# A change to a kernel

A Trainium2 kernel in Tile. Each change is traced through the code before it is run; then its result is given, and at the end why.

## The inputs

From the reference program:

~~~python
D_MODEL = 1024
BATCH = 1
SEQ = 512
DEPTH = 2
GRID_W = 64
CTX_LEN = 256
N_MIXERS = 2
N_ATTN_LAYERS = (DEPTH + N_MIXERS - 1) // N_MIXERS
N_RET_LAYERS = DEPTH // N_MIXERS
HEAD_DIM = 64
N_HEADS = D_MODEL // HEAD_DIM
N_KV_HEADS = N_HEADS // 4
GQA_GROUP = N_HEADS // N_KV_HEADS
WINDOW = 128
ATTN_BLOCK = 128
ATTN_PROJ = (N_HEADS + 2 * N_KV_HEADS) * HEAD_DIM
RET_HEADS = D_MODEL // 256
RET_QK_DIM = D_MODEL // RET_HEADS
RET_V_DIM = 2 * D_MODEL // RET_HEADS
RET_VWIDTH = 2 * D_MODEL
RET_CHUNK = 128
RET_PROJ = 2 * D_MODEL + 2 * RET_VWIDTH
D_FF = -(-8 * D_MODEL // (3 * 256)) * 256
ROPE_BASE = 10000.0
EPS = 1e-6
NEG_INF = -1e30
kernel_name = 'hybrid_swa_sink_retention_dit'
_drawn_inputs = setup_inputs
def setup_inputs(seed: int = 0) -> dict:
    key = jax.random.key(seed)
    ks = jax.random.split(key, 19)
    f32 = jnp.float32
    def nrm(k, shape, scale):
        return jax.random.normal(k, shape, f32) * scale
    gamma = 1.0 - 2.0 ** (-5.0 - np.arange(RET_HEADS))
    decay_init = jnp.asarray(np.log(gamma / (1.0 - gamma)), dtype=f32)
    return {
        'x': nrm(ks[0], (BATCH, SEQ, D_MODEL), 1.0),
        'c': nrm(ks[1], (BATCH, D_MODEL), 1.0),
        'ctx': nrm(ks[2], (BATCH, CTX_LEN, D_MODEL), 1.0),
        'c_ctx': nrm(ks[3], (D_MODEL,), 1.0),
        'ada_w': nrm(ks[4], (DEPTH, D_MODEL, 6 * D_MODEL), 0.5 * D_MODEL ** -0.5),
        'ada_b': nrm(ks[5], (DEPTH, 6 * D_MODEL), 0.02),
        'norm1_g': 1.0 + nrm(ks[6], (DEPTH, D_MODEL), 0.02),
        'norm2_g': 1.0 + nrm(ks[7], (DEPTH, D_MODEL), 0.02),
        'ffn_w_in': nrm(ks[8], (DEPTH, D_MODEL, 2 * D_FF), D_MODEL ** -0.5),
        'ffn_w_out': nrm(ks[9], (DEPTH, D_FF, D_MODEL), D_FF ** -0.5),
        'attn_w_qkv': nrm(ks[10], (N_ATTN_LAYERS, D_MODEL, ATTN_PROJ), D_MODEL ** -0.5),
        'attn_q_norm': 1.0 + nrm(ks[11], (N_ATTN_LAYERS, HEAD_DIM), 0.02),
        'attn_k_norm': 1.0 + nrm(ks[12], (N_ATTN_LAYERS, HEAD_DIM), 0.02),
        'attn_sink': nrm(ks[13], (N_ATTN_LAYERS, N_HEADS), 0.5),
        'attn_w_o': nrm(ks[14], (N_ATTN_LAYERS, N_HEADS * HEAD_DIM, D_MODEL), (N_HEADS * HEAD_DIM) ** -0.5),
        'ret_w_qkvg': nrm(ks[15], (N_RET_LAYERS, D_MODEL, RET_PROJ), D_MODEL ** -0.5),
        'ret_decay_logit': decay_init[None, None, :] + nrm(ks[16], (N_RET_LAYERS, 2, RET_HEADS), 0.01),
        'ret_gn_g': 1.0 + nrm(ks[17], (N_RET_LAYERS, RET_VWIDTH), 0.02),
        'ret_w_o': nrm(ks[18], (N_RET_LAYERS, RET_VWIDTH, D_MODEL), RET_VWIDTH ** -0.5),
    }
def setup_inputs(seed=0):
    import zlib
    import numpy as np
    out = dict(_drawn_inputs(seed))
    spreads = {}
    factors = {'norm1_g': 7.681,
     'norm2_g': 6.412,
     'attn_q_norm': 8.0,
     'attn_k_norm': 8.0,
     'attn_sink': 8.0,
     'ret_gn_g': 8.0}
    for name, (base, spread) in spreads.items():
        noise = np.random.default_rng([zlib.crc32(name.encode()), seed]).standard_normal(out[name].shape)
        drawn = base * np.exp(spread * noise) if base else spread * noise
        out[name] = jnp.asarray(drawn.astype(out[name].dtype))
    for name, factor in factors.items():
        out[name] = (out[name] * factor).astype(out[name].dtype)
    return out
~~~

## The kernel

This version passes the check below. Parts that the changes do not touch are left out, as marked.

~~~python
import math
from contextlib import ExitStack
import concourse.bass as bass
import concourse.tile as tile
from concourse import mybir
from concourse._compat import with_exitstack
F32 = mybir.dt.float32
F32R = mybir.dt.float32r
BF16 = mybir.dt.bfloat16
AF = mybir.ActivationFunctionType
ALU = mybir.AluOpType
P = 128
# ... lines 13 to 31 left out
HALVES = (slice(0, 256), slice(256, 512))
# ... lines 33 to 46 left out
def dit_kernel(ctx, tc, xT, cT, crow, small, consts, masks, tabs0, tabs1, jtab, adaQ, adaN, adaT, wst, wgu, wfo, wgu1, wfo1, out):
    nc = tc.nc
    mult, add, sub = ALU.mult, ALU.add, ALU.subtract
# ... lines 50 to 54 left out
    rp = ctx.enter_context(tc.tile_pool(name="rp", bufs=1, reuse_waits="tile"))
    psJ = ctx.enter_context(tc.tile_pool(name="psJ", bufs=1, reuse_waits="tile", space=PSUM))
    def T(pool, cols, tag, bufs, dt=F32):
# ... lines 58 to 80 left out
    def after(ins, others):
        for o in others if not by_hand[0] else ():
            tc.add_manual_dep(ins.ins, o.ins.name, order, reason="table set turn")
    def ln_exp_turn():
        pre = nc.scalar.preload_act_table_set("natural_log_exp_and_others")
        after(pre, turn["silu"])
        turn.update(pre=pre, lnexp=[], silu=[])
    def lnexp(*args, **kw):
        ins = nc.scalar.activation(*args, **kw)
        after(ins, [turn["pre"]])
        turn["lnexp"].append(ins)
        return ins
    def silu(out_, in_):
        ins = nc.scalar.activation(out_, in_, AF.Silu)
        after(ins, turn["silu"][:1] or turn["lnexp"])
# ... lines 96 to 106 left out
    def w_parts(pool, own=2):
        bufs = own
        if ring:
            pool, bufs = ring[wsel[0] % len(ring)], 2
        elif wsel[0] % (2 + own) < 2:
            pool, bufs = rp, 2
        wsel[0] += 1
        return T(pool, 1024, "whi", bufs, F32R), T(pool, 1024, "wlo", bufs, F32R)
    def next_w(pool, own=2, raw=None, behind=(), late=()):
        raw = raw or w_raw()
        w = w_parts(pool, own)
        after(split(raw, *w, behind), late)
# ... lines 119 to 128 left out
    def project_pair(ws, hs, os, between=None, at=2):
        for k in range(KT):
            for w, o in zip(ws, os):
# ... lines 132 to 134 left out
    def split(t, hi, lo, behind=()):
        after(nc.scalar.copy(hi, t), behind)
        return nc.vector.tensor_tensor(lo, t, hi, op=sub)
# ... lines 138 to 159 left out
    def neg_half_rstd(y, z, tot, count, behind=()):
        after(lnexp(y, tot, AF.Ln, scale=1.0 / count, bias=eps), behind)
        lnexp(y, y, AF.Exp, scale=-0.5)
        ins = nc.scalar.activation(z, y, AF.Square, scale=0.5 / math.sqrt(count))
# ... lines 164 to 173 left out
        ins = nc.scalar.activation(sq, t[:, c], AF.Square)
        eng.tensor_tensor(ssq[s][:, c], ssq[s][:, c], sq, op=add)
        return ins
    def rms(s, c=slice(None), bank=pj, behind=()):
# ... lines 178 to 180 left out
        after(nc.tensor.matmul(tot, ones, y, start=True, stop=True), behind)
        return neg_half_rstd(y, t_sq(n), tot, D)
    hpool = [None, None]
    def t_h(s):
        return T(hpool[s] or hpool[0], 512, ("h", "hc")[s], (16, 8)[s], F32R)
# ... lines 186 to 192 left out
    def modulate(l, s, which, k, res, h, c=slice(None), t=None, behind=()):
# ... lines 194 to 196 left out
        after(nc.vector.scalar_tensor_tensor(t, res[k][:, c], acol[l, s, which][:, k:k + 1], y, mult, mult), behind)
# ... lines 198 to 219 left out
    def ada_tile(l, part, d, streams, cr, behind, room, w=None):
        j = part * 8 + d
        w, res = ada_load(l, part, d, room) if w is None else w, []
        for s in streams:
# ... lines 224 to 227 left out
            after(res[-1], behind)
        return res
    junk_tag = ["y0"]
    A = ExitStack()
    psA = A.enter_context(tc.tile_pool(name="psA", bufs=1, reuse_waits="tile", space=PSUM))
    hpool[0] = A.enter_context(tc.tile_pool(name="hA", bufs=1, reuse_waits="tile", side="right"))
# ... lines 234 to 243 left out
    ccol = cond_columns(hpool[0])
    after(nc.scalar.preload_act_table_set("silu_and_others"), turn["lnexp"])
# ... lines 246 to 313 left out
    def split_low():
        i = lows.pop(0)
# ... lines 316 to 335 left out
    first_unit = [T(akv, 512, "k", 8) for _ in range(KT)]
# ... lines 337 to 341 left out
    kvv = [T(ps_v, 512, "kvv", 3) for _ in range(3)]
# ... lines 343 to 352 left out
    def hidden0(s, *ks, between=()):
        y, ts = ssq[s], []
        for k in ks:
            if s == 1 and k == 0:
                off_grid(hpool[0], 48)
            h[s].append(h_tiles(s))
            if s == 1 and k == 0:
                off_grid(hpool[0], 16)
# ... lines 361 to 365 left out
        for k, t in zip(ks, ts):
# ... lines 367 to 377 left out
    def values(s, q, tiles=None):
# ... lines 379 to 407 left out
    with tc.manual_schedule(engines={mybir.EngineType.PE, mybir.EngineType.DVE, mybir.EngineType.Activation}):
# ... lines 409 to 451 left out
        q0_rows = [(row(F32R), row(F32R)) for _ in range(2)]
        for i, (hi, lo) in enumerate(q0_rows):
            split(q0_raw[:, i * 512:(i + 1) * 512], hi, lo)
# ... lines 455 to 486 left out
    def make_q(j, rows=None):
# ... lines 488 to 543 left out
        def third():
            part(1, 3, KT)
            shape(1)
        return [first, second, third, norms]
    q0 = make_q(0, q0_rows)
    with tc.manual_schedule(engines={mybir.EngineType.PE}):
# ... lines 550 to 556 left out
        for e in range(2):
            k1, k2 = key_parts(e, kn[1], "kc", 2)
            kc[e], kc[2 + e] = ((k1[:, c], k2[:, c]) for c in HALVES)
# ... lines 560 to 575 left out
    class Block:
        def __init__(self, g, s, b):
            self.g, self.s, self.b = g, s, b
            self.lk = list(range(max(0, b - 1), min(4, b + 2))) if s == 0 else []
# ... lines 580 to 583 left out
        def score(self, i):
# ... lines 585 to 590 left out
            qt = q[hd, s][:, b * P:(b + 1) * P]
# ... lines 592 to 603 left out
            for c0, w, m0, parts in runs:
                bank = pS()[:, :w]
                for p0, pw, kk in parts:
                    for r in range(2):
                        keys = kk[g][r] if kk is kc else kk[g][r][:, x0:x0 + pw]
                        nc.tensor.matmul(bank[:, p0:p0 + pw], qt, keys, start=r == 0, stop=r == 1)
# ... lines 610 to 639 left out
        def output(self):
# ... lines 641 to 650 left out
            for ki, (t, tt) in enumerate(zip(self.keys, self.tt)):
# ... lines 652 to 660 left out
            if g == NKV - 1:
# ... lines 662 to 664 left out
                for e in range(2):
                    hi, lo = o_t[s][2 * g + e]
                    cs = slice(b * P, b * P + P)
                    split(O[:, e * P:e * P + P], hi[:, cs], lo[:, cs])
# ... lines 669 to 685 left out
    def splits_o(g, s, bp):
        def head(e):
            def go(behind):
# ... lines 689 to 693 left out
                split(src, hi[:, cs], lo[:, cs], behind)
# ... lines 695 to 699 left out
    def sum_copy(dst, src, behind):
        after(nc.sync.dma_start(flat(dst), flat(src), max_dma_last_dim=ROW), [behind] if behind else [])
    def sum_add(dst, src, behind):
        after(nc.gpsimd.dma_start(flat(dst), flat(src), accum_op=add, max_dma_last_dim=ROW), [behind] if behind else [])
# ... lines 704 to 718 left out
    def spread(steps, turns):
        for st, n in zip(steps, turns):
# ... lines 721 to 732 left out
    after(nc.scalar.activation(t1, dec, AF.Abs), [turn["pre"], mask_end])
# ... lines 734 to 750 left out
    early = [2, 3, 0, 1]
    wo_w = {}
    def context_out(d, w):
        o = pj(SC)
        project(w, o_t[1], o)
        ins = gated_add(1, 0, 2, d, o, cres)
        add_square(1, int(d != early[0]), cres[d])
# ... lines 758 to 764 left out
    for g in range(NKV):
        final = g == NKV - 1
        for i, (s, b) in enumerate((latent + context, latent + context, mixed, late)[g]):
# ... lines 768 to 779 left out
            if (g, i) >= SPLIT_AT:
                first = len(parts_o) == 18
                for _ in range(PARTS_AT[g, i]):
                    parts_o.pop(0)([copy])
# ... lines 784 to 786 left out
            for d in {3: early[:1], 4: early[1:3], 5: early[3:]}.get(i, ()) if final else ():
# ... lines 788 to 802 left out
    for d4 in range(0, KT, 4):
# ... lines 804 to 807 left out
        for d in range(d4, d4 + 4):
# ... lines 809 to 812 left out
            if (0, d) in WO_ADA:
                last_ada = ada_tile(0, *ada_wo.pop(0), (0, 1), cr, [ins], wo_p)
        for d in range(d4, d4 + 4) if d4 else ():
            ins = context_out(d, w[d - d4])
            if d == 4:
                after(last_ada[1], [ins])
# ... lines 819 to 829 left out
    def quarter_sums(g, u, behind=(), later=()):
        l_, r_ = slice(0, 512), slice(512, 1024)
        after(nc.vector.tensor_tensor(g[:, l_], u[:, l_], g[:, l_], op=sub), behind)
        nc.vector.tensor_tensor(u[:, l_], u[:, r_], u[:, l_], op=sub)
        after(nc.vector.tensor_tensor(u[:, r_], u[:, r_], g[:, l_], op=sub), later)
# ... lines 835 to 846 left out
    tm = [op_t() for _ in range(KT)]
    A = {(k, 0): parts(T(ep, 768, "aq", 8, F32R)) for k in range(KT)}
# ... lines 849 to 858 left out
    def context_shape(behind):
        rms(1, behind=behind)
        for k in range(KT):
            for s, c in ((0, slice(384, SX)), (1, slice(SX, WIDE))):
# ... lines 863 to 868 left out
                else:
                    after(ins, [last_shape])
            split(tm[k][:, THIRDS[1]], *A[k, 1])
    park = T(fp, 2048, "crow", 1)
    def token_sums():
        h1, h2 = THIRDS
        for k in range(4):
# ... lines 876 to 882 left out
            for n, t in ((1, t2[:, h2]), (3, t1[:, h2]), (2, t1[:, h1])):
                S[n, k] = parts(quarter())
                split(t, *S[n, k])
    def last_sum():
        for k in range(4):
            S[4, k] = parts(quarter())
            split(park[:, k * 384:(k + 1) * 384], *S[4, k])
# ... lines 890 to 927 left out
    def first_two(w, w1):
        a, ts = new_act(0), []
        for i in range(2):
# ... lines 931 to 935 left out
            if i == 0:
                for shift in context_shifts:
                    after(shift, turn["silu"][-1:])
# ... lines 939 to 949 left out
    def ada_next(behind=()):
        args = ada_q.pop(0)
        ada_tile(*args, cr, behind, fp, ada_w.pop())
# ... lines 953 to 956 left out
    L_, R_ = slice(0, 512), slice(512, 1024)
# ... lines 958 to 961 left out
    def load_up(pos):
        u = tile[pos]["u"] = raw_turn()
        nc.sync.dma_start(u[:, R_], wgu[3, pos])
        nc.sync.dma_start(u[:, L_], wgu[2, pos])
        nc.gpsimd.dma_start(u[:, L_], wgu[3, pos], accum_op=add)
# ... lines 967 to 970 left out
    def split_gate(pos):
        t = tile[pos]
        t["b11"] = w_parts(fp, 1)
        split(t["g"], *t["b11"])
        nc.vector.tensor_tensor(t["g"][:, L_], t["t"], t["u"][:, R_], op=add)
    def split_sum(pos):
        t = tile[pos]
        t["w1"] = T(fp, 512, "bhi", 1, F32R), T(fp, 512, "blo", 1, F32R)
        split(t["t"], *t["w1"])
        nc.vector.tensor_tensor(t["g"][:, R_], t["g"][:, R_], t["g"][:, L_], op=add)
# ... lines 981 to 986 left out
    def seven(pos, jobs):
# ... lines 988 to 991 left out
        b24 = w_parts(fp, 1)
        split(t["g"], *b24)
# ... lines 994 to 999 left out
        b3 = w_parts(fp, 1)
        split(t["u"], *b3)
# ... lines 1002 to 1029 left out
    def spare_w(raw, late=()):
        w = T(fp, 1024, "wraw", 1, F32R), T(fp, 1024, "adaw", 1, F32R)
        after(split(raw, *w), late)
# ... lines 1033 to 1052 left out
    def fo_split_tokens(i):
        n = fo[i][0].shape[1]
        x = [T(ep, WIDE, "aq", 8, F32R)[:, 0:n] for _ in range(2)]
        split(fo[i][0], *x)
        fo[i][0] = x
    def fo_split_weights(i):
        n = fo[i][1].shape[1]
        w = [t[:, 0:n] for t in w_parts(fp, 1)]
        split(fo[i][1], *w)
# ... lines 1062 to 1066 left out
    def fo_step(i, o, first, joined=False):
        parts_, end = [], [fo.pop(j) for j in ((i, i + 1) if joined else (i,))]
# ... lines 1069 to 1111 left out
    def context_total(ds, first, last, behind=()):
        for d in ds:
            ins = nc.tensor.matmul(ctx_sum[0], ones, ctx_sq[d], start=d == first, stop=d == last, skip_group_check=True)
            after(ins, behind)
        return ins
    ctx_sq = {}
    def unit(u):
        w = [T(hq, 768, "aq", 20)[:, 0:512] for _ in range(KT - 4 * (u == 11))]
# ... lines 1120 to 1127 left out
    ada_q = [t for pair in zip(ada_both, ada_one) for t in pair] + ada_one[16:]
# ... lines 1129 to 1147 left out
    ends.pop(0)()
    h_rest, h_first, hm, early, ctx_sum = [], [], [], [], []
    def first_quarters(k, half):
        if k < 4:
            return h_first[k][:, 0:SC], h_first[k][:, SC:2 * SC]
        return [a[:, HALVES[half]] for a in h_rest[k - 4]]
    def latent_norm(half, ks, group=1):
        b, y, c = mods[1, 0], ssq[0], HALVES[half]
# ... lines 1156 to 1164 left out
    def first_rms():
        tot = pj(SC)
        nc.tensor.matmul(tot, ones, ssq[0][:, HALVES[0]], start=True, stop=True)
        neg_half_rstd(ssq[0][:, HALVES[0]], t_sq(SC), tot, D)
# ... lines 1169 to 1204 left out
    def last_squares():
        y, c = ssq[0], slice(384, SX)
        for d in range(4):
# ... lines 1208 to 1211 left out
            ins = nc.vector.tensor_tensor(y[:, c], y[:, c], sq, op=add)
# ... lines 1213 to 1221 left out
    def gates_negated():
        ends.pop(0)()
# ... lines 1224 to 1231 left out
    def split_chunk(raw, behind=()):
        w = w_parts(hpool[0])
        last_split[0] = split(raw, *w, behind)
        return w
    last_split, rope_end, rope_sum, other_sums = [None], [None], [None], []
# ... lines 1237 to 1241 left out
    with tc.manual_schedule(engines=Hand):
# ... lines 1243 to 1267 left out
        for i, (prod, m) in enumerate(FO):
# ... lines 1269 to 1293 left out
            if i == 2:
                Q.close()
                H = ExitStack()
                hpool[0] = H.enter_context(tc.tile_pool(name="hR", bufs=1, reuse_waits="tile", side="right"))
                h_rest += [(T(hpool[0], 512, "aq", 11, F32R), T(hpool[0], 512, "aq", 11, F32R)) for _ in range(4)]
                h_first += [T(hpool[0], 512, "aq", 11, F32R) for _ in range(3)]
                off_grid(hpool[0], 16)
                h_first.insert(0, T(hpool[0], 512, "aq0", 1, F32R))
                hm += [T(hpool[0], 512, "qk", 8) for _ in range(KT)]
        fo_add(o, 0, 1)
        last_square = last_squares()
        b11.append(split_chunk(b11.pop()))
# ... lines 1306 to 1313 left out
    qa = R.enter_context(tc.tile_pool(name="qa", bufs=1, reuse_waits="tile"))
    qp = R.enter_context(tc.tile_pool(name="qp", bufs=1, reuse_waits="tile"))
    W4 = lambda n: T(psR, 512, n, 2)
    hpool[1] = qp
    off_grid(qp, 48)
    h_sum = [(T(hS, 512, "sA", 16, F32R), T(hS, 512, "sA", 16, F32R)) for _ in range(KT)]
    def t_qk(dt=F32R):
        return T(hpool[0], 512, "qk", 8, dt)
    def operands(first, sums):
        def of(n):
            if isinstance(n, int):
                return lambda k: [a[:, HALVES[n % 2 if n < 3 else n == 3]] for a in sums[2 * k + (n in (2, 3))]]
            return lambda k: first(4 * (n[1] == "2") + k, int(n[0]) - 1)
        return of
    def token_sums(hm, part, sh2, sums, behind=(), ops=(add, sub), amid=None):
        q1, q2 = HALVES
# ... lines 1330 to 1332 left out
        for k in range(4):
            t1, t2 = hm[k], hm[k + 4]
            after(nc.vector.scalar_tensor_tensor(t2[:, q2], t1[:, q2], sh2[:, k:k + 1], t2[:, q2], add, plus), behind)
            nc.vector.tensor_tensor(t1[:, q2], t1[:, q1], t1[:, q2], op=sub)
            nc.vector.scalar_tensor_tensor(t1[:, q1], t2[:, q2], shift[:, k:k + 1], t1[:, q1], sub, sub)
            mid = split(t1, *sums[2 * k + 1])
# ... lines 1339 to 1343 left out
    def other_parts():
        while other_sums:
            split(*other_sums.pop(0))
# ... lines 1347 to 1365 left out
    def product_v(os, a, w, first, tiles=(0, 1), by_k=False, ks=range(4)):
# ... lines 1367 to 1374 left out
    def rope_pair(o, cos1, sin1, behind=()):
        res = []
        for op, f0, f1 in ((sub, cos1, sin1), (add, sin1, cos1)):
            a, b = t_hn(SX), t_sq(SX)
            after(nc.vector.tensor_tensor(a, o[0], f0, op=mult), behind)
            after(nc.vector.tensor_tensor(b, o[1], f1, op=mult), behind)
            rope_sum[:] = [nc.vector.tensor_tensor(a, a, b, op=op)] + rope_sum[:1]
            hi, lo = t_qk(), t_qk()
            rope_end[0] = split(a, hi, lo)
            res.append((hi, lo))
        return res
    def strips(hd, behind=(), soon=()):
# ... lines 1387 to 1391 left out
        after(lnexp(dx[:, 512:896], jt[:, 128:512], AF.Exp, scale=lf), behind)
        after(lnexp(dx[:, 0:384], jt[:, 0:384], AF.Exp, scale=nlb, bias=dcol[:, 2, hd:hd + 1]), soon)
# ... lines 1394 to 1398 left out
        after(lnexp(dcx, jt[:, 0:640], AF.Exp, scale=lf, bias=dcol[:, 0, hd:hd + 1]), soon)
# ... lines 1400 to 1404 left out
        if hd == 0:
            strip_sums.extend(sums)
        return dx, dcx
    strip_sums = []
# ... lines 1409 to 1414 left out
    def values_first(w, between=None):
# ... lines 1416 to 1422 left out
        vt = [T(rp, 512, "res", 12) for _ in range(4)]
# ... lines 1424 to 1430 left out
    def act_copy(dst, src, behind):
        after(nc.scalar.dma_start(flat(dst), flat(src), max_dma_last_dim=ROW), [behind] if behind else [])
    def pool_copy(dst, src, behind):
        after(nc.gpsimd.dma_start(flat(dst), flat(src), max_dma_last_dim=ROW), [behind] if behind else [])
# ... lines 1435 to 1441 left out
    def place(hd, steps, at):
        for st, where in zip(steps, at):
# ... lines 1444 to 1452 left out
        if (hd, where) in places:
            places[hd, where](ins)
    ends = []
    def totals():
        context_total(range(4), 4, 3)
        ends.append(context_norm([]))
        ends.append(rms(0, HALVES[1]))
    with tc.manual_schedule(engines={mybir.EngineType.PE}):
        b11, Yv, vt = values_first(b11, totals)
    normed, other_rms = ends
    latent_norm(1, range(KT))
    for hd in range(RH):
        bq = chunk_base + 16 * hd
        bv, bg = bq + 4, bq + 8
        def other_values():
            b21 = [split_chunk(chunk(bv + i)) for i in (2, 3)] if hd else \
                [split_chunk(raw, [last_square]) for raw in b21_raw]
            Xv = [W4("X"), W4("X")]
            product_v(Xv, quarter_of("12"), b21, True)
            for t in range(2):
                nc.vector.tensor_tensor(vt[t], vt[t], Xv[t], op=add)
            c = cv if hd else context_values(b11)
            product_v(c, context_half(1), b21, False)
            vt.extend((T(rp, 512, "y0", 1), T(qp, 512, "vc", 1)))
            for t in range(2):
                nc.scalar.copy(vt[4 + t], c[t])
        if hd == 0:
            other_values()
        r11, r21 = chunk(bq), chunk(bq + 1)
        k11, k21 = split_chunk(r11), split_chunk(r21)
        qx, w2 = [], []
        def weight_sum():
            qx.extend((chunk(bq + 2, True), chunk(bq + 3, True)))
            add_chunk(qx[0], bq + 3)
            nc.vector.tensor_tensor(r11, qx[0], r11, op=add)
            w2.extend(split_chunk(r11))
        if hd == 0:
            sums = token_sums(hm, 0, T(qp, 16, "sh2", 1), h_sum, [normed], (sub, add), weight_sum)
            dx, dcx = strips(0, [sums], [normed])
        cos1, sin1 = rope_tables()
        Y, X, kc = W4("Y"), W4("X"), W4("X")
        kt, qt = [[T(qa, 512, "gate", 4) for _ in range(2)] for _ in range(2)]
        halves = lambda o: enumerate((o[:, 0:SC], o[:, SC:2 * SC]))
        product_q(Y, quarter_of("11"), k11, True)
        for e, o in halves(Y):
            nc.scalar.copy(kt[e][:, HALVES[0]], o)
        product_q(X, quarter_of("12"), k21, True)
        later = [nc.vector.tensor_tensor(kt[e][:, HALVES[0]], kt[e][:, HALVES[0]], o, op=add)
                 for e, o in halves(X)]
        product_q(kc, context_half(0), k11, True)
        product_q(kc, context_half(1), k21, False)
        kch = []
        def context_keys():
            for e, o in halves(kc):
                kk = T(qp, 512, "rkc", 2, F32R)
                after(split(o, kk[:, 0:SC], kk[:, SC:]), [] if hd else rope_end)
                kch.append((kk[:, 0:SC], kk[:, SC:]))
        if hd:
            context_keys()
        if hd:
            weight_sum()
        q12, q22 = qx
        other_parts()
        if hd:
            nc.vector.tensor_tensor(r21, r21, r11, op=add)
        else:
            for i in (0, 2, 3):
                add_chunk(r21, bq + i)
        nc.vector.tensor_tensor(r11, r11, q22, op=sub)
        w1 = split_chunk(r11)
        first = [] if hd else [last_split[0]]
        for ins in later:
            after(ins, first)
        w3, w22 = (split_chunk(r, first) for r in (q12, q22))
        if hd:
            w4 = split_chunk(r21)
        Y2 = W4("Y")
        product_q(Y, quarter_of(2), w2, False)
        for e, o in halves(Y):
            nc.scalar.copy(qt[e][:, HALVES[0]], o)
        product_q(Y2, quarter_of(1), w1, True)
        for e, o in halves(Y2):
            copied = nc.scalar.copy(qt[e][:, HALVES[1]], o)
        if hd == 0:
# ... lines 1537 to 1546 stand in the diff
        if hd:
            qh = rope_pair(qt, cos1, sin1)
            other_values()
        g12, w2, w4 = [], [], []
        v11 = []
        for i in range(2):
# ... lines 1553 to 1558 stand in the diff
            w3 = [split_chunk(g) for g in g12]
            for i in range(2):
                add_chunk(v11[i], bv + 2 + i)
                w4.append(split_chunk(v11[i]))
        else:
            ready, w3, lows = last_split[:], [], []
            for g in g12:
                w3.append(split_chunk(g))
                lows += last_split
            for i in range(2):
                add_chunk(v11[i], bv + 2 + i)
            qh = rope_pair(qt, cos1, sin1, ready)
# ... lines 1571 to 1578 stand in the diff
            nc.scalar.copy(gate[t], Yv[t])
        product_v(Yv, quarter_of(3), w3, False)
        for t in range(2):
            nc.scalar.copy(gate[2 + t], Yv[t])
        if hd == 0:
            w4 = [split_chunk(v, rope_end) for v in v11]
            v_end = last_split[:]
            context_keys()
        def last_values(t):
            product_v(Yv, quarter_of("22"), w4, False, (t,))
            nc.scalar.copy(vt[2 + t], Yv[t])
        if hd:
            last_values(0)
        ov = [W4("X"), W4("X"), W4("Y"), W4("Y")]
        def scores(m):
            s = 0 if m < 4 else 1
            mm = m - 4 * s
            tok = slice(mm * P, mm * P + P)
            v = T(qw, 1024, "wx", 4, F32R)
            casts.append([nc.scalar.copy(v[:, 0:512], vt[m])])
            after(nc.vector.tensor_tensor(v[:, 512:], vt[m], v[:, 0:512], op=sub), [] if hd else v_end)
            so = pj()
            kk = kh if s == 0 else kch
            for i in range(2):
                khi, klo = kk[i]
                qhi, qlo = qh[i]
                nc.tensor.matmul(so, khi[:, tok], qhi, start=i == 0, stop=False)
                nc.tensor.matmul(so, khi[:, tok], qlo, start=False, stop=False)
                nc.tensor.matmul(so, klo[:, tok], qhi, start=False, stop=i == 1)
            sd = t_hn(SX)
            dec_ap = dx[:, 384 - 128 * mm:896 - 128 * mm] if s == 0 else dcx[:, 128 - 128 * mm:640 - 128 * mm]
            sds.append(nc.vector.scalar_tensor_tensor(sd, so, 1.0 / 16.0, dec_ap, mult, mult))
            ss = T(qw, 1024, "wx", 4, F32R)
            casts[m].append(nc.scalar.copy(ss[:, 0:512], sd))
            nc.vector.tensor_tensor(ss[:, 512:], sd, ss[:, 0:512], op=sub)
            return (v[:, 0:512], v[:, 512:]), (ss[:, 0:512], ss[:, 512:])
        def accumulate(m, v, sc):
            for n in range(4):
                ns = slice(n * P, n * P + P)
                nc.tensor.matmul(ov[n], sc[0][:, ns], v[0], start=m == 0, stop=False)
                nc.tensor.matmul(ov[n], sc[0][:, ns], v[1], start=False, stop=False)
                nc.tensor.matmul(ov[n], sc[1][:, ns], v[0], start=False, stop=m == 5)
        sds, casts = [], []
        pend = scores(0)
        if hd == 0:
            last_values(0)
        last_values(1)
        for m in range(1, 6):
            cur = scores(m)
            now(hd, f"s{m}", sds[m])
            accumulate(m - 1, *pend)
            pend = cur
        accumulate(5, *pend)
        w1 = []
        for i in range(2):
            g, v = chunk(bg + i), chunk(bv + i)
            after(nc.vector.tensor_tensor(g, g, v, op=add), sds[i:2 * i] if hd else rope_end)
            w1.append(split_chunk(g, casts[2] if hd and i else ()))
        w22 = [split_chunk(chunk(bg + 2 + i), casts[3 + i] if hd else sds[5:] if i else ()) for i in range(2)]
        Zg = [W4("Z"), W4("Z")]
        last = hd == RH - 1
        product_v(Zg, quarter_of(1), w1, True)
        for t in range(2):
            nc.vector.tensor_tensor(gate[2 + t], Zg[t], gate[2 + t], op=sub)
        product_v(Zg, quarter_of(4), w22, False, (0,))
        if hd:
            ln_exp_turn()
        small_t = T(rp, 256, "y1", 1)
        mv = small_t[:, 0:64]
        mean, var = mv[:, 0:8:2], mv[:, 1:8:2]
        r, z = mv[:, 8:12], mv[:, 12:16]
        for n in range(4):
            bst = small_t[:, 64 + 16 * n:70 + 16 * n]
            nc.vector.bn_stats(bst, ov[n])
            nc.vector.bn_aggr(mv[:, 2 * n:2 * n + 2], bst)
        lnexp(r, var, AF.Ln, bias=eps)
        lnexp(r, r, AF.Exp, scale=-0.5)
        nc.vector.tensor_tensor(z, r, r, op=mult)
        nc.vector.scalar_tensor_tensor(z, var, EPS, z, add, mult)
        nc.vector.tensor_scalar(z, z, -0.5, 1.5, op0=mult, op1=add)
# ... lines 1659 to 1670 left out
        yt = [(t_qk(), t_qk()) for _ in range(4)]
# ... lines 1672 to 1684 left out
        if last:
            transposes(1)
            turned(HALVES[1])
# ... lines 1688 to 1699 left out
        def out_tile(d, c, tags="XY"):
            while len(w) * 2 <= d:
                w.append(next_w(hpool[0]))
            oo = (W4(tags[d % 2]) if tags[d % 2] != "j" else pj())[:, c]
            for k in range(4):
                c0 = k * 256 + (d % 2) * P
                mm3(oo, [p[c0 // 512][:, c0 % 512:c0 % 512 + P] if type(p) is list else p[:, c0:c0 + P]
# ... lines 1707 to 1709 left out
        if hd < RH - 1:
            for d in range(KT):
                now(hd, f"o{d}", out_tile(d, slice(0, SX)))
            continue
        for i in range(4):
            if i < 2:
                raw = w_raw()
                w.append([[T(qp, 512, "hc", 8, F32R) for _ in range(2)] for _ in range(2)])
                for j in range(2):
                    split(raw[:, j * 512:(j + 1) * 512], w[i][0][j], w[i][1][j])
            else:
                w.append((T(rp, 1024, "whi", 2, F32R), T(rp, 1024, "wlo", 2, F32R)))
                split(w_raw(), *w[i], turns[3:4])
# ... lines 1723 to 1726 left out
        def first_weights(room, behind=()):
# ... lines 1728 to 1730 left out
            after(nc.scalar.copy(hi, raw), behind)
# ... lines 1732 to 1734 left out
        hm = [T(hM, 512, "hm", 8) for _ in range(KT)]
        hx = [(T(hX, 512, "hx0", 2, F32R), T(hX, 512, "hx0", 2, F32R))]
        off_grid(hX, 48)
        hx += [(T(hX, 512, "hx", 14, F32R), T(hX, 512, "hx", 14, F32R)) for _ in range(KT - 1)]
        off_grid(hX, 16)
        done = []
        def second_norm(k, c, behind=()):
            return modulate(1, 0, 1, k, xr, hx[k], c, hm[k][:, c], behind)
        ln_exp_turn()
        for i, c in ((0, HALVES[1]), (1, HALVES[0])):
            for d in range(KT):
# ... lines 1746 to 1748 left out
                if (i, d) == (0, 3):
                    transposes(0)
                    turned(HALVES[0])
                    after(turn["pre"], turns[7:8])
                if (i, d) in ((0, 5), (0, 7)):
                    first_weights(wx_parts)
                if (i, d) == (1, 1):
                    rms(0, HALVES[1])
                if i == 1 and d > 1:
                    done.append(second_norm(d - 2, HALVES[1], [ins]))
                if i == 1 and d > 3:
                    after(ins, done[d - 4:d - 3])
        done += [second_norm(k, HALVES[1]) for k in (KT - 2, KT - 1)]
        for i in (5, 7):
            weights_end = first_weights(hW_parts, done[i:i + 1])
            after(weights_end, done[-1:])
    norm_end, half_end = [], []
    def second_half(behind):
        norm_end.append(rms(0, HALVES[0], behind=behind))
        for k in range(KT):
            half_end.append(second_norm(k, HALVES[0]))
# ... lines 1770 to 1777 left out
    sA = [(T(fp, 512, "sA", 16, F32R), T(fp, 512, "sA", 16, F32R)) for _ in range(KT)]
    off_grid(fp, 16)
    operand_a = operands(lambda k, half: [a[:, HALVES[half]] for a in hx[k]], sA)
    bank = lambda n: T(psF, 512, n, 2)[:, 0:SC]
    ax = lambda: T(fa, 512, "ax", 8)
    h1, h2 = HALVES
    kept, pairs, tile = [], [], {}
    saved1 = [dp.tile([6, P, 2, SC], F32, name=f"saved1{m}") for m in range(PAIRS // 2 + 1)]
    def new_act(j):
# ... lines 1787 to 1790 left out
        pairs.append((kept[-1][:, HALVES[len(pairs) % 2]], ax(), ax()))
# ... lines 1792 to 1803 left out
    def half(i):
        return [(a[:, HALVES[i]], b[:, HALVES[i]]) for a, b in hx]
    def finish(go, uo, j):
        a, t = new_act(j), t_hn(SX)
        silu(t, go)
        for i, c in enumerate(HALVES):
            ins = nc.vector.tensor_tensor(a[i], t[:, c], uo[:, c], op=mult)
# ... lines 1811 to 1813 left out
    def first_two():
        banks = [(T(psF, 512, "X", 2), T(psF, 512, "Y", 2)) for _ in range(2)]
        for i in (1, 0):
            c = HALVES[i]
# ... lines 1818 to 1820 left out
    def plain(w):
        go, uo = T(psF, 512, "X", 2), T(psF, 512, "Y", 2)
        for i, c in enumerate(HALVES):
# ... lines 1824 to 1834 left out
    def load_up(pos):
        u = tile[pos]["u"] = T(fp, 1024, "wraw", 3)
        nc.sync.dma_start(u[:, R_], wgu1[3, pos])
        nc.sync.dma_start(u[:, L_], gu_rows(1, pos))
# ... lines 1839 to 1841 left out
    def split_gate(pos):
        t = tile[pos]
        t["b11"] = w_parts(fp)
        split(t["g"], *t["b11"])
    def second_sum(pos):
        t = tile[pos]
        nc.vector.tensor_tensor(t["g"][:, L_], t["t"], t["u"][:, R_], op=add)
    def split_sum(pos):
        t = tile[pos]
        t["w1"] = T(hM, 512, "hm", 8, F32R), T(hM, 512, "hm", 8, F32R)
        split(t["t"], *t["w1"])
        nc.vector.tensor_tensor(t["g"][:, R_], t["g"][:, R_], t["g"][:, L_], op=add)
    def split_sums(pos):
        t = tile[pos]
        t["b24"] = w_parts(fp)
        split(t["g"], *t["b24"])
    def last_gate(pos):
        t = tile.pop(pos)
# ... lines 1860 to 1863 left out
    def seven(pos):
# ... lines 1865 to 1870 left out
        b3 = w_parts(fp)
        split(t["u"], *b3)
# ... lines 1873 to 1919 left out
    def fo_split(i):
        x, w = fo[i]
        ws, xs = [t[:, 0:w.shape[1]] for t in w_parts(fp)], [T(hX, 512, "hx", 14, F32R)[:, 0:x.shape[1]] for _ in range(2)]
        split(w, *ws)
        split(x, *xs)
        fo[i] = [xs, ws]
    def fo_step(i, o, first, joined=False):
        parts_, k = [], 2 * FO[i][1]
        for j in (i, i + 1) if joined else (i,):
            x, w = fo.pop(j)
            for n in range(x[0].shape[1] // SC):
                parts_.append((k, [t[:, HALVES[n]] for t in x], w, n * 512))
# ... lines 1932 to 1945 left out
    def fo_add(o, d0, half, minus=False, store=None):
        for d in range(d0, d0 + 4):
            t = xr[d][:, HALVES[half]]
            g = mods[1, 0][:, 0 if minus else 5, d:d + 1]
            nc.vector.scalar_tensor_tensor(t, o[d - d0], g, t, mult, add)
            if store:
                store.dma_start(out[:, d, HALVES[half]], t)
    first_two()
    after(nc.vector.tensor_scalar(mods[1, 0][:, 0], mods[1, 0][:, 5], -1.0, None, op0=mult), sds[5:])
# ... lines 1955 to 1963 left out
    third = plain(w)
# ... lines 1965 to 1970 left out
    fo.clear()
# ... lines 1972 to 2016 left out
    for hd in range(RH):
# ... lines 2018 to 2116 left out
~~~

## The check

Each version is built for the chip and then run in the instruction-level simulator with its race detector on. The run must end, and the outputs must be finite and agree with the reference within bounds. A version can fail by a data race, a semaphore race, a deadlock, NaN or inf, wrong values, a read of memory that it has not written, or a refusal by the build. The simulator fills memory that was never written with NaN and refuses most reads of bytes that still belong to an earlier tile. Tile gives a tile its slot at its first write; tiles of one tag take their slots in the order in which the code first writes them, while other ready work may be reordered; a deadlock over slots is found when the kernel is built.

## Change 1, to the kernel above

~~~diff
--- before.py
+++ after.py
@@ -1537,10 +1537,12 @@
             w4 = split_chunk(r21, [copied])
         product_q(Y, quarter_of(3), w3, False)
         for e, o in halves(Y):
-            nc.vector.tensor_tensor(qt[e][:, HALVES[1]], qt[e][:, HALVES[1]], o, op=sub)
+            third = nc.vector.tensor_tensor(qt[e][:, HALVES[1]], qt[e][:, HALVES[1]], o, op=sub)
         product_q(Y2, quarter_of(4), w22, False)
         for e, o in halves(Y2):
-            nc.vector.tensor_tensor(qt[e][:, HALVES[0]], o, qt[e][:, HALVES[0]], op=sub)
+            fourth = nc.vector.tensor_tensor(qt[e][:, HALVES[0]], o, qt[e][:, HALVES[0]], op=sub)
+        for ins, behind in zip(strip_sums, (third, fourth)):
+            after(ins, [behind])
         product_q(Y, quarter_of("22"), w4, False)
         for e, o in halves(Y):
             nc.scalar.copy(kt[e][:, HALVES[1]], o)
@@ -1553,6 +1555,12 @@
             g12.append(chunk(bg + i, True))
             add_chunk(g12[i], bg + 2 + i)
             v11.append(chunk(bv + i))
+            if hd == 0 and i:
+                w2.append(w_parts(hpool[0]))
+                for c in (L_, R_):
+                    after(nc.vector.tensor_tensor(v11[i][:, c], g12[i][:, c], v11[i][:, c], op=add), strip_sums)
+                    last_split[0] = split(v11[i][:, c], w2[i][0][:, c], w2[i][1][:, c])
+                continue
             nc.vector.tensor_tensor(v11[i], g12[i], v11[i], op=add)
             w2.append(split_chunk(v11[i]))
         if hd:
@@ -1571,8 +1579,6 @@
             for low, ins in zip(lows, rope_sum[1::-1]):
                 after(low, [ins])
         kh = rope_pair(kt, cos1, sin1)
-        while strip_sums:
-            after(strip_sums.pop(), rope_sum[:1])
         gate = [T(qa, 512, "gate", 4) for _ in range(4)]
         product_v(Yv, quarter_of(2), w2, False)
         for t in range(2):
~~~

### Trace

1. The hunks in the diff's order.
   - Hunk 1 names the last DVE subtraction into `qt[1][:, HALVES[1]]` as `third`, and the last into `qt[1][:, HALVES[0]]` as `fourth`. It then adds manual edges from the members of `strip_sums` to them. No buffer, bank or tag changes.
   - Hunk 2, for `hd == 0` and `i == 1`, takes the weight parts with `w_parts(hpool[0])`. It does the add into `v11[1]` and the split in two column halves, `L_` and `R_`, each add behind `strip_sums`.
   - Hunk 3 removes `while strip_sums: after(strip_sums.pop(), rope_sum[:1])`.

2. Hunk 2, operands and shapes. `L_, R_ = slice(0, 512), slice(512, 1024)` is bound earlier in the same function. `split_gate` slices 1024-wide tiles with it, so both names resolve.
   - `w_parts` returns two 1024-column F32R tiles (`"whi"`, `"wlo"`). `split(v11[i][:, c], w2[i][0][:, c], w2[i][1][:, c])` writes columns 0 to 511, then 512 to 1023.
   - At i = 1, `w2` already has the i = 0 entry from `split_chunk`, so `w2[1]` is the pair just appended. Both halves are written before `product_v(Yv, quarter_of(2), w2, False)` reads them.
   - The adds read and write SBUF at the same columns, element for element, and the split follows on the same half. The values equal those of the single full-width form.

3. Hunk 2, what `continue` skips. It skips `nc.vector.tensor_tensor(v11[i], g12[i], v11[i], op=add)` and `w2.append(split_chunk(v11[i]))`, both of which the two halves replace.
   - `split_chunk` also sets `last_split[0]`; the new line sets it to the `R_` half's low part. `ready = last_split[:]` therefore delays `rope_pair(qt, ...)` until that instruction. This is only an added order, since data dependences are tracked separately.
   - One `w_parts` call replaces one `w_parts` call, so `wsel` advances equally and the slot rotation is unchanged. This closes.

4. Hunk 1 at hd = 0. `dx, dcx = strips(0, [sums], [normed])` runs before the query products and ends with `if hd == 0: strip_sums.extend(sums)`. The contents of `sums` stand in left-out lines; `zip` takes at most two of them.
   - `third` and `fourth` are bound in loops of two trips, so both names exist and hold the e = 1 instruction.
   - Does hd = 0 make a cycle on its own? `third` needs `product_q(Y, quarter_of(3), w3, False)`, `fourth` needs `product_q(Y2, quarter_of(4), w22, False)`. The printed operands are token sums, weight chunks and `qt`. None of them reads `dx` or `dcx`. The first printed readers of the strips are the `dec_ap` operands in `scores`, which come later in the same head.
   - The added edge in hunk 2, `v11[1]` behind `strip_sums`, runs in the same direction: fourth, strip sums, `v11[1]`, `ready`, rope. No printed path returns from there to `third` or `fourth`. At hd = 0 the order closes.

5. Hunk 3 with hunk 1 at hd = 1. Who empties `strip_sums` now?
   - In the earlier version `strip_sums.pop()` emptied the list in head 0, so in heads 1 to 3 the `while` ran zero times. That line is removed, and the new code only iterates with `zip(strip_sums, (third, fourth))` and passes the list to `after`. Neither shortens it.
   - `strip_sums = []` stands once, before the head loop. No printed line in the loop clears it.
   - The new `for ins, behind in zip(...)` stands at the loop body's own level, beside `product_q(Y, quarter_of("22"), w4, False)`, not under `if hd == 0:`. It therefore runs at hd = 0, 1, 2 and 3.
   - At hd = 1 the list still holds head 0's instructions. `after(ins, [behind])` becomes: head 0's strip sum waits for head 1's `third`, and its second sum for head 1's `fourth`. Heads 2 and 3 add the same against still later instructions.

6. Is that edge really added? `after` loops `for o in others if not by_hand[0] else ()` and calls `tc.add_manual_dep(ins.ins, o.ins.name, order, ...)`. The lines that set `by_hand` are left out.
   - The head loop stands outside every printed `with tc.manual_schedule(...)`; the last one before it, on PE, closes after `values_first`. The removed line itself used `after` here on an instruction traced earlier, so forward edges in this loop are the code's normal means.
   - Tile schedules on leaving the context, so the edge is weighed with all others.

7. Does head 1's `third` depend on head 0's strip sums? Follow it back.
   - `third` of head 1 writes `qt[e][:, HALVES[1]]`, where `qt` comes from `T(qa, 512, "gate", 4)`. Head 0 takes four tiles for `kt`, `qt`, then four more for `gate = [T(qa, 512, "gate", 4) for _ in range(4)]`. Head 1's four `kt`, `qt` tiles reuse the four slots that head 0's `gate` held.
   - Those slots are free only after the last access to head 0's `gate`. One printed access is `nc.vector.tensor_tensor(gate[2 + t], Zg[t], gate[2 + t], op=sub)`. The gate's last use, together with the normalised output, is in left-out lines, so a path that rests only on printed lines is needed as well.

8. A printed path through PSUM. In head 0, `ov = [W4("X"), W4("X"), W4("Y"), W4("Y")]` takes both slots of `"X"` and both of `"Y"` (`W4` has 2 per tag).
   - The first write of `ov` is in `accumulate(0, ...)`, whose operand `sc` is split from `sd`. `sd` is written by `scalar_tensor_tensor(sd, so, 1.0 / 16.0, dec_ap, mult, mult)` with `dec_ap` cut from `dx` or `dcx`.
   - In head 1, `Y, X, kc = W4("Y"), W4("X"), W4("X")` follows in tag order. Head 1's `Y` needs a `"Y"` slot that head 0's `ov[2]` or a later tile of the tag held, so it waits until `bn_stats(bst, ov[n])` has read it. Tiles of one tag are first written in code order, so head 1's `Y` cannot pass ahead of `ov`.
   - Head 1's `third` reads that `Y` after `product_q(Y, quarter_of(3), w3, False)`. Thus `third` of head 1 comes after head 0's `ov`, after `sd`, after the strips.

9. Closing the loop. Are the members of `strip_sums` on the way to `dx` and `dcx`? Their writing lines (1400 to 1404) are left out; the name `sums` and the return of `dx, dcx` beside them indicate sums into the strips. If they write the strips, `sd` of head 0 waits for them.
   - A second printed link does not need that: hunk 2 puts head 0's `v11[1]` add behind every strip sum. That add feeds `w2[1]`, then `product_v(Yv, quarter_of(2), w2, False)`, then later updates of `Yv` and `last_values`, which writes `vt[2 + t]`. `scores(m)` casts `vt[m]` to `v`, and `accumulate` writes `ov` from it. So head 0's completed `ov` comes after the strip sums in any case.
   - Cycle: strip sum of head 0, `v11[1]` add, `w2[1]`, `Yv`, `vt[2]`, `ov`, release of the `"Y"` slot, head 1's `Y`, head 1's `third`, back to the strip sum of head 0.

10. Weighing. The half-width rewrite is sound, and the edges at head 0 are acyclic on the printed lines. The undrained `strip_sums` makes heads 1 to 3 order head 0's instructions behind later heads. The cycle is present in every schedule, and a wait cycle through slots is found at the build, ahead of any value. Only an unseen clearing of the list or an unseen state of `by_hand` would remove it. The forecast is a deadlock.

Verdict before the run: it deadlocks (chance of passing: 6 in 100).

### Result

The version deadlocked.

~~~text
DeadlockException: Deadlock detected!
Tile rj_10697 (needed by I-10698, InstDMACopy from kernel.py::1388) is waiting for a slot of tag 'rj' (without tag= or offset=, a tile's tag is its name) of pool 'qp' (bufs=1); all of that tag's slots are held by rj_10009.
Tile wraw_10608 (needed by I-10609, InstDMACopy from kernel.py::1228) is waiting for a slot of tag 'wraw' (without tag= or offset=, a tile's tag is its name) of pool 'rp' (bufs=2); all of that tag's slots are held by wraw_10280, wraw_10290.
If the tiles on a line above must be live at the same time, raise bufs= for their tag or give some of them another tag.
  line 2118, in kernel: with tile.TileContext(nc) as tc:
~~~

## Trying a fix

Step 5 found this fault and step 9 closes its cycle. rj_10009 and wraw_10280, wraw_10290 are likely head 0's rope table and held chunks, stalling rj_10697 and wraw_10608. The edges must stay in head 0; clearing the list beforehand would starve hunk 2.

~~~diff
--- before.py
+++ after.py
@@ -1542,5 +1542,5 @@
         for e, o in halves(Y2):
             fourth = nc.vector.tensor_tensor(qt[e][:, HALVES[0]], o, qt[e][:, HALVES[0]], op=sub)
-        for ins, behind in zip(strip_sums, (third, fourth)):
+        for ins, behind in zip(strip_sums, (third, fourth)) if hd == 0 else ():
             after(ins, [behind])
         product_q(Y, quarter_of("22"), w4, False)
~~~

Head 0's strip sums now wait only for head 0's `third` and `fourth`, which read no strip on the printed lines, so the edge back from head 1 is gone. Hunk 2 still finds the list full and is itself limited to `hd == 0`. No tile or tag changes. The risk left is a slot cycle inside head 0 through left-out lines, or a race that the removed rope edge had hidden. A pass is likely. Chance of passing: 82 in 100.

The patched version passed the check.

The run confirms that confining the edges to head 0 cures the fault in the simulator's check (the patched version was not run on a chip). It gives up no part of the change: later heads wanted no such edge. What the tiles rj_10009, wraw_10280 and wraw_10290 hold was a guess at left-out lines, marked likely, and the pass does not settle it. No run tested hunk 2 alone.

## Why change 1 failed

An instruction cannot wait for one that depends on it. The rule comes from the code's own dependences, and the message confirms that a deadlock followed. Before the change, head 0 emptied the list with `strip_sums.pop()`, so the `while` loop made no trip in heads 1 to 3 and no edge could lead from an earlier head's strip sums to a later head's instructions.

On a chip. The build stops while the instructions are being ordered, so no program exists and nothing reaches a chip.

The trace in hindsight. The verdict was right, by the right cause. Steps 5, 8 and the second link of step 9 decided it, and they hold.

Step 6 rested on the left-out setting of `by_hand`. The deadlock, gone once the edges of heads 1 to 3 are left out, settles that they were added. Step 9's remark that the sums write into the strips stays a guess, and its second link did not need it. No step foresaw which tags would be named. The trace claimed no second fault, and the patched version keeps the half-width split that steps 2 and 3 closed.

To carry over. When a change replaces a loop that pops a list with one that only iterates over it, inside a body run once per head, check who empties the list and whether later trips hang an earlier head's instructions behind their own.
